# Split-precision path for most u tiles of the mixer input projection, with the vector engine's early order rearranged

A Trainium2 kernel in raw Bass, reviewed for correctness before it was run.

## The reference

~~~python
import math
import jax, jax.numpy as jnp
from jax import lax
import numpy as np
D_MODEL = 1024
BATCH = 1
SEQ = 512
DEPTH = 2
DEC_BATCH = 1
DEC_SEQ = 256
PAST_LEN = 128
N_MEM = 256
EPS = 1e-6
S5_WIDTH = D_MODEL // 2
S5_GROUP = 16
S5_GROUPS = S5_WIDTH // S5_GROUP
S5_STATE = 64
GLA_HEADS = 4
GLA_DV = (D_MODEL // 2) // GLA_HEADS
GLA_DK = GLA_DV // 2
GLA_RANK = 16
GLA_TAU = 16.0
GLA_CHUNK = 64
GLA_QK = GLA_HEADS * GLA_DK
GLA_V = GLA_HEADS * GLA_DV
EV_COLS = S5_WIDTH + 2 * GLA_QK + 2 * GLA_V + 2 * GLA_RANK
EV_SPLITS = (S5_WIDTH, S5_WIDTH + GLA_QK, S5_WIDTH + 2 * GLA_QK,
             S5_WIDTH + 2 * GLA_QK + GLA_V, S5_WIDTH + 2 * GLA_QK + 2 * GLA_V)
DIFF_HEADS = 8
DIFF_DK = 64
DIFF_DV = 2 * DIFF_DK
Q_BLOCK = 128
X_HEADS = 4
X_DH = D_MODEL // X_HEADS
D_FF = 4 * D_MODEL
N_EVEN = (DEPTH + 1) // 2
N_ODD = DEPTH // 2
kernel_name = "hybrid_s5_gla_diffattn_encoder"
def rms_norm(x, g):
    xf = x.astype(jnp.float32)
    y = xf * lax.rsqrt(jnp.mean(xf * xf, axis=-1, keepdims=True) + EPS)
    return (y * g.astype(jnp.float32)).astype(x.dtype)
def alibi_slopes(n_heads):
    return jnp.asarray(2.0 ** (-8.0 * np.arange(1, n_heads + 1, dtype=np.float32) / n_heads), jnp.float32)
def s5_direction(u, lam_re, lam_im, log_step, b_re, b_im, c_re, c_im, reverse):
    f32 = jnp.float32
    lam = lax.complex(lam_re.astype(f32), lam_im.astype(f32))
    step = jnp.exp(log_step.astype(f32))[:, None]
    lam_bar = jnp.exp(lam * step)
    b = lax.complex(b_re.astype(f32), b_im.astype(f32))
    b_bar = ((lam_bar - 1.0) / lam)[..., None] * b
    c = lax.complex(c_re.astype(f32), c_im.astype(f32))
    bu = jnp.einsum('gpc,blgc->blgp', b_bar, u.astype(jnp.complex64))
    a = jnp.broadcast_to(lam_bar, bu.shape)
    def combine(left, right):
        a_l, b_l = left
        a_r, b_r = right
        return a_r * a_l, a_r * b_l + b_r
    _, states = lax.associative_scan(combine, (a, bu), axis=1, reverse=reverse)
    return jnp.einsum('gcp,blgp->blgc', c, states).real
def s5_mixer(u, lam_re, lam_im, log_step, b_re, b_im, c_re, c_im, d, w_glu):
    bsz, L, _ = u.shape
    ug = u.astype(jnp.float32).reshape(bsz, L, S5_GROUPS, S5_GROUP)
    y = (s5_direction(ug, lam_re[0], lam_im[0], log_step[0], b_re[0], b_im[0], c_re[0], c_im[0], False)
         + s5_direction(ug, lam_re[1], lam_im[1], log_step[1], b_re[1], b_im[1], c_re[1], c_im[1], True)
         + d.astype(jnp.float32) * ug)
    y = jax.nn.gelu(y.reshape(bsz, L, S5_WIDTH))
    y = y * jax.nn.sigmoid(y @ w_glu.astype(jnp.float32))
    return y.astype(u.dtype)
def gla_direction(q, k, v, g):
    bsz, L, H, dk = q.shape
    dv = v.shape[-1]
    C = GLA_CHUNK
    n = L // C
    q = q.reshape(bsz, n, C, H, dk)
    k = k.reshape(bsz, n, C, H, dk)
    v = v.reshape(bsz, n, C, H, dv)
    bcum = jnp.cumsum(g.reshape(bsz, n, C, H, dk), axis=2)
    blast = bcum[:, :, -1:]
    bref = bcum[:, :, C // 2 - 1:C // 2]
    q_rel = q * jnp.exp(bcum - bref)
    k_rel = k * jnp.exp(bref - bcum)
    scores = jnp.einsum('bnihd,bnjhd->bnhij', q_rel, k_rel)
    causal_in_chunk = jnp.tril(jnp.ones((C, C), dtype=bool))
    scores = jnp.where(causal_in_chunk, scores, 0.0)
    o_intra = jnp.einsum('bnhij,bnjhe->bnihe', scores, v)
    k_out = k * jnp.exp(blast - bcum)
    chunk_kv = jnp.einsum('bnjhd,bnjhe->bnhde', k_out, v)
    decay = jnp.exp(blast[:, :, 0])
    def step(S, inp):
        dec, kv = inp
        return dec[..., None] * S + kv, S
    S0 = jnp.zeros((bsz, H, dk, dv), jnp.float32)
    _, S_prev = lax.scan(step, S0, (jnp.moveaxis(decay, 1, 0), jnp.moveaxis(chunk_kv, 1, 0)))
    S_prev = jnp.moveaxis(S_prev, 0, 1)
    o_inter = jnp.einsum('bnihd,bnhde->bnihe', q * jnp.exp(bcum), S_prev)
    return (o_intra + o_inter).reshape(bsz, L, H, dv)
def gla_mixer(q, k, v, og, glr, w_gate, b_gate, norm_g):
    f32 = jnp.float32
    bsz, L, _ = q.shape
    qh = q.astype(f32).reshape(bsz, L, GLA_HEADS, GLA_DK) * (GLA_DK ** -0.5)
    kh = k.astype(f32).reshape(bsz, L, GLA_HEADS, GLA_DK)
    vh = v.astype(f32).reshape(bsz, L, GLA_HEADS, GLA_DV)
    lr = glr.astype(f32).reshape(bsz, L, 2, GLA_RANK)
    logit = jnp.einsum('blzr,zrk->blzk', lr, w_gate.astype(f32)) + b_gate.astype(f32)
    g = (jax.nn.log_sigmoid(logit) / GLA_TAU).reshape(bsz, L, 2, GLA_HEADS, GLA_DK)
    flip = lambda t: jnp.flip(t, axis=1)
    o = (gla_direction(qh, kh, vh, g[:, :, 0])
         + flip(gla_direction(flip(qh), flip(kh), flip(vh), flip(g[:, :, 1]))))
    o = rms_norm(o, norm_g).reshape(bsz, L, GLA_V)
    return (o * jax.nn.silu(og.astype(f32))).astype(q.dtype)
def diff_attention(h, w_in, q_norm, k_norm, lq1, lk1, lq2, lk2, sub_norm, lambda_init):
    f32 = jnp.float32
    bsz, L, _ = h.shape
    proj = (h @ w_in).astype(f32)
    q, k, v = jnp.split(proj, 3, axis=-1)
    q = rms_norm(q.reshape(bsz, L, DIFF_HEADS, 2, DIFF_DK), q_norm) * (DIFF_DK ** -0.5)
    k = rms_norm(k.reshape(bsz, L, DIFF_HEADS, 2, DIFF_DK), k_norm)
    v = v.reshape(bsz, L, DIFF_HEADS, DIFF_DV)
    lam = (jnp.exp(jnp.sum(lq1.astype(f32) * lk1.astype(f32)))
           - jnp.exp(jnp.sum(lq2.astype(f32) * lk2.astype(f32))) + lambda_init)
    slopes = alibi_slopes(DIFF_HEADS)[:, None, None]
    nblk = L // Q_BLOCK
    qb = jnp.moveaxis(q.reshape(bsz, nblk, Q_BLOCK, DIFF_HEADS, 2, DIFF_DK), 1, 0)
    kpos = jnp.arange(L, dtype=f32)
    def block(args):
        qblk, i = args
        qpos = (i * Q_BLOCK + jnp.arange(Q_BLOCK)).astype(f32)
        bias = -slopes * jnp.abs(qpos[:, None] - kpos[None, :])
        s = jnp.einsum('bqhzd,bkhzd->bzhqk', qblk, k) + bias[None, None]
        p = jax.nn.softmax(s, axis=-1)
        attn = p[:, 0] - lam * p[:, 1]
        return jnp.einsum('bhqk,bkhe->bqhe', attn, v)
    o = lax.map(block, (qb, jnp.arange(nblk)))
    o = jnp.moveaxis(o, 0, 1).reshape(bsz, L, DIFF_HEADS, DIFF_DV)
    o = rms_norm(o, sub_norm) * (1.0 - lambda_init)
    return o.reshape(bsz, L, DIFF_HEADS * DIFF_DV).astype(h.dtype)
def cross_attention(h, m, w_q, w_kv, w_o, q_norm, k_norm):
    f32 = jnp.float32
    bsz, L, _ = h.shape
    q = rms_norm((h @ w_q).astype(f32).reshape(bsz, L, X_HEADS, X_DH), q_norm) * (X_DH ** -0.5)
    kv = (m @ w_kv).astype(f32).reshape(bsz, m.shape[1], 2, X_HEADS, X_DH)
    k = rms_norm(kv[:, :, 0], k_norm)
    v = kv[:, :, 1]
    p = jax.nn.softmax(jnp.einsum('bqhd,bmhd->bhqm', q, k), axis=-1)
    o = jnp.einsum('bhqm,bmhd->bqhd', p, v).reshape(bsz, L, D_MODEL)
    return o.astype(h.dtype) @ w_o
def trunk(x, mem, p):
    for layer in range(DEPTH):
        h = rms_norm(x, p['norm_mix'][layer])
        if layer % 2 == 0:
            e = layer // 2
            proj = h @ p['ev_w_in'][e]
            u, q, k, v, og, glr = jnp.split(proj, EV_SPLITS, axis=-1)
            y_s5 = s5_mixer(u, p['s5_lambda_re'][e], p['s5_lambda_im'][e], p['s5_log_step'][e],
                            p['s5_b_re'][e], p['s5_b_im'][e], p['s5_c_re'][e], p['s5_c_im'][e],
                            p['s5_d'][e], p['s5_w_glu'][e])
            y_gla = gla_mixer(q, k, v, og, glr, p['gla_w_gate'][e], p['gla_b_gate'][e], p['gla_norm'][e])
            y = jnp.concatenate([y_s5, y_gla], axis=-1).astype(x.dtype) @ p['ev_w_out'][e]
        else:
            o = layer // 2
            lambda_init = 0.8 - 0.6 * math.exp(-0.3 * layer)
            y = diff_attention(h, p['od_w_in'][o], p['diff_q_norm'][o], p['diff_k_norm'][o],
                               p['diff_lambda_q1'][o], p['diff_lambda_k1'][o],
                               p['diff_lambda_q2'][o], p['diff_lambda_k2'][o],
                               p['diff_norm'][o], lambda_init) @ p['od_w_out'][o]
        x = x + y.astype(x.dtype)
        h = rms_norm(x, p['norm_cross'][layer])
        m = rms_norm(mem, p['norm_mem'][layer])
        x = x + cross_attention(h, m, p['x_w_q'][layer], p['x_w_kv'][layer], p['x_w_o'][layer],
                                p['x_q_norm'][layer], p['x_k_norm'][layer]).astype(x.dtype)
        h = rms_norm(x, p['norm_mlp'][layer])
        x = x + (jnp.square(jax.nn.relu(h @ p['mlp_w1'][layer])) @ p['mlp_w2'][layer]).astype(x.dtype)
    return x
def setup_inputs(seed: int = 0) -> dict:
    key = jax.random.key(seed)
    ks = iter(jax.random.split(key, 64))
    f32 = jnp.float32
    nrm = lambda shape, scale: scale * jax.random.normal(next(ks), shape, f32)
    gain = lambda shape: 1.0 + 0.02 * jax.random.normal(next(ks), shape, f32)
    E, O, G, P = N_EVEN, N_ODD, S5_GROUPS, S5_STATE
    n_idx = jnp.arange(P, dtype=f32)
    return {
        'x_prompt': nrm((BATCH, SEQ, D_MODEL), 1.0),
        'x_sample': nrm((DEC_BATCH, DEC_SEQ, D_MODEL), 1.0),
        'mem_prompt': nrm((BATCH, N_MEM, D_MODEL), 1.0),
        'mem_sample': nrm((DEC_BATCH, N_MEM, D_MODEL), 1.0),
        'norm_mix': gain((DEPTH, D_MODEL)),
        'norm_cross': gain((DEPTH, D_MODEL)),
        'norm_mem': gain((DEPTH, D_MODEL)),
        'norm_mlp': gain((DEPTH, D_MODEL)),
        'ev_w_in': nrm((E, D_MODEL, EV_COLS), D_MODEL ** -0.5),
        'ev_w_out': nrm((E, D_MODEL, D_MODEL), D_MODEL ** -0.5),
        's5_lambda_re': -0.5 + nrm((E, 2, G, P), 0.01),
        's5_lambda_im': math.pi * n_idx + nrm((E, 2, G, P), 0.01),
        's5_log_step': jax.random.uniform(next(ks), (E, 2, G), f32, math.log(1e-3), math.log(1e-1)),
        's5_b_re': nrm((E, 2, G, P, S5_GROUP), (2.0 * S5_GROUP) ** -0.5),
        's5_b_im': nrm((E, 2, G, P, S5_GROUP), (2.0 * S5_GROUP) ** -0.5),
        's5_c_re': nrm((E, 2, G, S5_GROUP, P), (2.0 * P) ** -0.5),
        's5_c_im': nrm((E, 2, G, S5_GROUP, P), (2.0 * P) ** -0.5),
        's5_d': nrm((E, G, S5_GROUP), 1.0),
        's5_w_glu': nrm((E, S5_WIDTH, S5_WIDTH), S5_WIDTH ** -0.5),
        'gla_w_gate': nrm((E, 2, GLA_RANK, GLA_QK), GLA_RANK ** -0.5),
        'gla_b_gate': nrm((E, 2, GLA_QK), 0.1),
        'gla_norm': gain((E, GLA_DV)),
        'od_w_in': nrm((O, D_MODEL, 3 * D_MODEL), D_MODEL ** -0.5),
        'od_w_out': nrm((O, D_MODEL, D_MODEL), D_MODEL ** -0.5),
        'diff_q_norm': gain((O, DIFF_DK)),
        'diff_k_norm': gain((O, DIFF_DK)),
        'diff_lambda_q1': nrm((O, DIFF_DK), 0.1),
        'diff_lambda_k1': nrm((O, DIFF_DK), 0.1),
        'diff_lambda_q2': nrm((O, DIFF_DK), 0.1),
        'diff_lambda_k2': nrm((O, DIFF_DK), 0.1),
        'diff_norm': gain((O, DIFF_DV)),
        'x_w_q': nrm((DEPTH, D_MODEL, D_MODEL), D_MODEL ** -0.5),
        'x_w_kv': nrm((DEPTH, D_MODEL, 2 * D_MODEL), D_MODEL ** -0.5),
        'x_w_o': nrm((DEPTH, D_MODEL, D_MODEL), D_MODEL ** -0.5),
        'x_q_norm': gain((DEPTH, X_DH)),
        'x_k_norm': gain((DEPTH, X_DH)),
        'mlp_w1': nrm((DEPTH, D_MODEL, D_FF), D_MODEL ** -0.5),
        'mlp_w2': nrm((DEPTH, D_FF, D_MODEL), D_FF ** -0.5),
    }
def reference(x_prompt, x_sample, mem_prompt, mem_sample, norm_mix, norm_cross, norm_mem, norm_mlp,
              ev_w_in, ev_w_out, s5_lambda_re, s5_lambda_im, s5_log_step, s5_b_re, s5_b_im,
              s5_c_re, s5_c_im, s5_d, s5_w_glu, gla_w_gate, gla_b_gate, gla_norm,
              od_w_in, od_w_out, diff_q_norm, diff_k_norm, diff_lambda_q1, diff_lambda_k1,
              diff_lambda_q2, diff_lambda_k2, diff_norm, x_w_q, x_w_kv, x_w_o, x_q_norm, x_k_norm,
              mlp_w1, mlp_w2):
    params = dict(norm_mix=norm_mix, norm_cross=norm_cross, norm_mem=norm_mem, norm_mlp=norm_mlp,
                  ev_w_in=ev_w_in, ev_w_out=ev_w_out, s5_lambda_re=s5_lambda_re,
                  s5_lambda_im=s5_lambda_im, s5_log_step=s5_log_step, s5_b_re=s5_b_re, s5_b_im=s5_b_im,
                  s5_c_re=s5_c_re, s5_c_im=s5_c_im, s5_d=s5_d, s5_w_glu=s5_w_glu,
                  gla_w_gate=gla_w_gate, gla_b_gate=gla_b_gate, gla_norm=gla_norm,
                  od_w_in=od_w_in, od_w_out=od_w_out, diff_q_norm=diff_q_norm, diff_k_norm=diff_k_norm,
                  diff_lambda_q1=diff_lambda_q1, diff_lambda_k1=diff_lambda_k1,
                  diff_lambda_q2=diff_lambda_q2, diff_lambda_k2=diff_lambda_k2, diff_norm=diff_norm,
                  x_w_q=x_w_q, x_w_kv=x_w_kv, x_w_o=x_w_o, x_q_norm=x_q_norm, x_k_norm=x_k_norm,
                  mlp_w1=mlp_w1, mlp_w2=mlp_w2)
    y_prompt = trunk(x_prompt, mem_prompt, params)
    y_sample = trunk(x_sample, mem_sample, params)
    return (y_prompt, y_sample)
_drawn_inputs = setup_inputs
def setup_inputs(seed=0):
    import zlib
    import numpy as np
    out = dict(_drawn_inputs(seed))
    spreads = {}
    factors = {'norm_cross': 8.0,
     'norm_mem': 8.0,
     's5_lambda_re': 8.0,
     's5_b_re': 3.555,
     's5_b_im': 3.639,
     's5_c_re': 3.57,
     's5_c_im': 3.621,
     'gla_b_gate': 3.125,
     'gla_norm': 6.203,
     'diff_q_norm': 8.0,
     'diff_k_norm': 8.0,
     'diff_lambda_q2': 4.173,
     'diff_norm': 7.661,
     'x_q_norm': 8.0,
     'x_k_norm': 8.0}
    for name, (base, spread) in spreads.items():
        noise = np.random.default_rng([zlib.crc32(name.encode()), seed]).standard_normal(out[name].shape)
        drawn = base * np.exp(spread * noise) if base else spread * noise
        out[name] = __import__('jax').numpy.asarray(drawn.astype(out[name].dtype))
    for name, factor in factors.items():
        out[name] = (out[name] * factor).astype(out[name].dtype)
    return out
~~~

## The kernel before

This version passed the check below.

Parts that the change does not touch are left out, as marked.

~~~python
import math
from collections import deque
from contextlib import ExitStack
from itertools import zip_longest
import numpy as np
import concourse.bass as bass
from concourse import mybir
F32 = mybir.dt.float32
F32R = mybir.dt.float32r
U8 = mybir.dt.uint8
ALU = mybir.AluOpType
ACT = mybir.ActivationFunctionType
AX = mybir.AxisListType
P = 128
D = 1024
KT = D // P
TP, TS = 512, 256
T = TP + TS
TT = T // P
M = 512
DEPTH = 2
FB = 4
NRAW = 5
NT_MIX = 17
EPS = 1e-6
G, NS, GC = 32, 64, 16
SC = 8
NCH = T // SC
GB = 8
NB = G // GB
LAG = 2 * SC - 1
LAGS = (SC - 1) * GC
MEM_AHEAD = 4
Y_STORES = SC
GH, DK, DV, CH = 4, 64, 128, 64
NC12 = T // CH
DH = 8
XH = 4
LAMBDA_INIT = 0.8 - 0.6 * math.exp(-0.3)
DIST = 896
MAGIC = 12582912.0
TWO_PI_HI = 6.28125
TWO_PI_LO = 2 * math.pi - 6.28125
# ... lines 44 to 53 left out
COLS, NPAR = _param_columns()
TAB = {"dist": (0, DIST), "masks": (DIST, 256), "chunkmask": (DIST + 256, 96)}
NTAB = DIST + 256 + 96
WT_ORDER = ["ev", "eo", "kv0", "kv1", "q0", "o0"] + [f"{n}0{fb}" for fb in range(FB) for n in ("up", "dn")] + ["din", "dout", "q1", "o1"] \
    + [f"{n}1{fb}" for fb in range(FB) for n in ("up", "dn")]
KV_ORDER = [i for h in range(4) for i in (2 * h, 2 * h + 1, 8 + 2 * h, 9 + 2 * h)]
WT = {}
for _n in WT_ORDER:
    WT[_n] = sum({"din": 24, "kv0": 16, "kv1": 16, "ev": 17}.get(_p, 8) for _p in WT_ORDER[:WT_ORDER.index(_n)])
class Signal:
    def __init__(self, ctx, nc, name):
        self.sem = ctx.enter_context(nc.semaphore(name))
# ... lines 66 to 96 left out
def build(nc, params, x_in, mem_in, wt_in, wglu_in, wgate_in, bc_in, tab_in, u_dram, y_dram, k_dram, v_dram, qk_dram, vog_dram,
          lr_dram, out):
    ctx = ExitStack()
    with ctx:
        def sb(name, shape, dt=F32, on=ctx):
            return on.enter_context(nc.sbuf_tensor(name, shape, dt))
# ... lines 103 to 107 left out
        ps = ctx.enter_context(nc.psum_tensor("ps", [P, 8, 512], F32))
        def pcol(name, lo=0, n=None):
            a, w = COLS[name]
            return par[:, a + lo:a + lo + (w if n is None else n)]
        ident, ones, ones64 = pcol("ident"), pcol("ones"), pcol("ones64")
        def banks(b, n=T):
            return ps[:, b:b + 2, :].rearrange("p b n -> p (b n)")[:, 0:n]
        dchain = sig("dchain")
        achain = sig("achain")
        dve_chain, act_chain = Chain(dchain), Chain(achain)
        wl_tail = [sig(f"wl{i}") for i in range(NRAW)]
        yd, lr_parked = sig("yd"), sig("lr_parked")
        wh_tail, wr_tail, td_tail = sig("wh"), sig("wr"), sig("td")
        over = ExitStack()
        wlo = sb("wlo", [P, NRAW, KT, P], F32R, on=over)
        over.close()
        wraw = sb("wraw", [P, NRAW, KT, P])
        whi = sb("whi", [P, 4, KT, P], F32R)
        over = ExitStack()
        mix_h = sb("mix_h", [P, KT, T], F32R, on=over)
        mix_l = sb("mix_l", [P, KT, T], F32R, on=over)
        over.close()
        in_hP = sb("in_hP", [P, KT, TP], F32R)
        in_lP = sb("in_lP", [P, KT, TP], F32R)
        def mixer_in():
            NHI = 3
            NT = NT_MIX
            NAT = 4
            fs = ExitStack()
            in_h, in_l = mix_h, mix_l
            mem = sb("mix_mem", [P, KT, TP], on=fs)
            ymem = sb("mix_ymem", [P, TP], on=fs)
            lr = sb("lr", [32, T], on=fs)
            ub = sb("mix_u", [P, 4, T], on=fs)
            sm = sb("s5small", [P, 25, G], on=fs)
            names = ["step", "zr", "zi", "kk", "r", "rh", "sin", "sinh", "cos", "mag", "r8", "lbr", "lbi", "nr", "den", "cr",
                     "ci", "t0", "t1", "t2", "t3", "p2r", "p2i", "p4r", "p4i"]
            S = {n: sm[:, i, :] for i, n in enumerate(names)}
            fine = sb("s5fine", [P, 2, G, 17], on=fs)
            coarse = sb("s5coarse", [P, 2, 6, G], on=fs)
            bbar = sb("bbar", [P, 2, G, GC], on=fs)
            cc = sb("cc", [P, 2, G, GC], on=fs)
            qf = sb("qf", [P, 2, SC, G], on=fs)
            qr = sb("qr", [P, 2, SC, G], on=fs)
            tabs = sb("s5tabs", [P, 2 * (SC + 1) * G + 2 * G * GC], on=fs)
            pw = tabs[:, 0:2 * (SC + 1) * G].rearrange("p (i n g) -> p i n g", i=2, g=G)
            bin_ = tabs[:, 2 * (SC + 1) * G:].rearrange("p (i g c) -> p i g c", i=2, g=G)
            spare2 = [tabs[:, T * i:T * i + T] for i in range(2)]
            dd = sb("dd", [GC, G, GC], on=fs)
            nqi = sb("nqi", [P, SC, G], on=fs)
            chunkmask = sb("chunkmask", [P, NCH], on=fs)
            cl = sb("cl", [P, 2, GB, SC, GC], on=fs)
# ... lines 160 to 235 left out
            def load_weight(eng, n):
                eng.dma_start(wraw[:, n % NRAW, :, :], wt_in[WT["ev"] + n].rearrange("p (k n) -> p k n", k=KT)).then_inc(wl[n % NRAW].sem, 16)
            def load_next(eng, n):
                if n + NRAW < NT:
                    load_weight(eng, n + NRAW)
                else:
                    m = n + NRAW - NT
                    eng.dma_start(wraw[:, n % NRAW, :, :], wt_in[WT["kv0"] + KV_ORDER[m]].rearrange("p (k n) -> p k n", k=KT))\
                        .then_inc(wl_tail[n % NRAW].sem, 16)
            def load_u(sp, b):
                src = u_dram[P * b:P * b + P].rearrange("(g c) s j -> s c g j", c=GC)
                for s in range(SC):
                    sp.dma_start(u2[b % 2][GC * s:GC * s + GC], src[s]).then_inc(ul[b % 2].sem, 16)
            def load_mt(eng, b, lo=0, hi=SC):
                eng.wait_ge(rt_ready.sem, b + 1)
                if b > 0:
# ... lines 252 to 255 left out
            def load_chunks(eng, group):
                for g_, w_, k_, n_ in chunk_at:
                    if g_ == group:
                        eng.dma_start(w_[:, 0:TP * n_].rearrange("p (k t) -> p k t", t=TP),
                                      mem_in[P * k_:P * (k_ + n_)].rearrange("(k p) t -> p k t", p=P)).then_inc(chunk_l[group].sem, 16)
            def store_y(eng, b, lo=0, hi=SC):
                eng.wait_ge(yg_ready.sem, b + 1)
                dst = y_dram[P * b:P * b + P].rearrange("(g c) t j -> t c g j", c=GC)
                for s in range(lo, hi):
                    eng.dma_start(dst[s], g3(yg)[GC * s:GC * s + GC]).then_inc(yd.sem, 16)
            def park(sp, n):
                if n == NT - 1:
                    sp.wait_ge(tf.sem, 2 * NT)
                    sp.dma_start(lr_dram, lr[:, :]).then_inc(lr_parked.sem, 16)
                if n not in parks:
                    return
                if is_v(n):
                    sp.wait_ge(vcopied.sem, n - 7)
                    sp.dma_start(vog_dram[:, 0:4 * T].rearrange("p (j n) -> p j n", n=GH * DV)[:, :, (n - 8) * P:(n - 7) * P],
                                 vst[:, n % 2, :].rearrange("p (j n) -> p j n", n=P)).then_inc(v_parked[n % 2].sem, 16)
                else:
                    sp.wait_ge(tf.sem, 2 * n + 2)
                    dst = qk_dram[:, (n - 4) * T:(n - 3) * T] if n < 8 else vog_dram[:, (n - 8) * T:(n - 7) * T]
                    sp.dma_start(dst, stage[:, n % 3, :]).then_inc(parked[n % 3].sem, 16)
            def pe_tile(pe, n):
                if n < NAT:
                    pe.wait_ge(wl[n % NRAW].sem, 16 * (n // NRAW + 1))
                else:
                    pe.wait_ge(wr.sem, n - NAT + 1)
                if n == NAT:
                    pe.wait_ge(ar.sem, KT)
                m = 32 if n == NT - 1 else P
                for z, (lo, hi) in enumerate(((0, TP), (TP, T))):
                    if n >= 1:
                        pe.wait_ge(tf.sem, 2 * n - 1 + z)
                    for k in range(KT):
                        if n == 0 and z == 0:
                            pe.wait_ge(an.sem, k + 1)
                        if n < NAT:
                            last = nc.tensor.matmul(ps[:, z, 0:hi - lo], wraw[:, n % NRAW, k, :], x[:, k, lo:hi],
                                                    start=(k == 0), stop=(k == KT - 1))
                            continue
                        for j, (w_, x_) in enumerate(((whi[:, n % NHI], in_h), (whi[:, n % NHI], in_l), (wlo[:, n % NRAW], in_h))):
                            last = nc.tensor.matmul(ps[0:m, z, 0:hi - lo], w_[:, k, 0:m], x_[:, k, lo:hi],
                                                    start=(k == 0 and j == 0), stop=(k == KT - 1 and j == 2))
                    last.then_inc(td.sem, 1)
            def pe_zeros():
                w_, x_ = mix_h[:, 0, 0:P], mix_h[:, 1, 0:TP]
                for i in range(33):
                    nc.tensor.matmul(ps[:, 7, :], w_, x_, start=(i == 0), stop=(i == 32))
            def pe_turn_v(pe, n):
                if not is_v(n):
                    return
                pe.wait_ge(tf.sem, 2 * n + 2)
                if n > 8:
                    pe.wait_ge(vcopied.sem, n - 8)
                for j in range(TT):
                    last = nc.tensor.transpose(banks(2)[:, j * P:(j + 1) * P], stage[:, n % 3, j * P:(j + 1) * P], ident)
                last.then_inc(vtile.sem, 1)
            def pe_vt(pe, b):
# ... lines 316 to 353 left out
            def pe_y(pe, b):
# ... lines 355 to 363 left out
                last.then_inc(y_done.sem, 1)
            def high(a, n):
                if n < NAT or n >= NT:
                    return
                a.wait_ge(wl[n % NRAW].sem, 16 * (n // NRAW + 1))
                if n >= NAT + NHI:
                    a.wait_ge(td.sem, 2 * (n - NHI + 1))
                nc.scalar.activation(whi[:, n % NHI, :, :], wraw[:, n % NRAW, :, :], ACT.Copy).then_inc(wh.sem, 1)
            def act_tile(a, n):
                high(a, n + NHI - 1)
                for z, (lo, hi) in enumerate(((0, TP), (TP, T))):
                    a.wait_ge(td.sem, 2 * n + 1 + z)
                    src = ps[:, z, 0:hi - lo]
                    if n < 4:
# ... lines 378 to 408 left out
            def high_tail(a, n):
                s_ = (NT + n) % NRAW
                a.wait_ge(wl_tail[s_].sem, 16)
                nc.scalar.activation(whi[:, (n + 3) % 4, :, :], wraw[:, s_, :, :], ACT.Copy).then_inc(wh_tail.sem, 1)
            def low_tail(v, n):
                s_ = (NT + n) % NRAW
# ... lines 415 to 430 left out
            def act_y(a, b):
# ... lines 432 to 435 left out
                nc.scalar.activation(g3(yg), yp, ACT.Gelu_apprx_tanh).then_inc(yg_ready.sem, 1)
            def low(v, n):
                if n >= NT:
                    return
                v.wait_ge(wh.sem, n - NAT + 1)
                nc.vector.tensor_tensor(wlo[:, n % NRAW, :, :], wraw[:, n % NRAW, :, :], whi[:, n % NHI, :, :].bitcast(F32), ALU.subtract)\
                    .then_inc(wr.sem, 1)
            def v_parts(b):
                spare = stf if b == 0 else ubf
# ... lines 445 to 502 left out
            def dve_states(v, b):
# ... lines 504 to 509 left out
                nc.vector.memset(both[NS:P, :, TP // SC - 1:NCH:NCH - TP // SC], 0.0).then_inc(st_ready.sem, 1)
            def dve_mem_root(v):
                bank, to = ps[:, 4, :], ymem[:, :]
                v.wait_ge(mroot.sem, 1)
# ... lines 514 to 523 left out
            def dve_mem_residue(v, k):
                v.wait_ge(mah.sem, k + 1)
                nc.vector.tensor_tensor(in_lP[:, k, :], mbuf[k % len(mbuf)], in_hP[:, k, :].bitcast(F32), ALU.subtract).then_inc(mar.sem, 1)
            TILES = [(6, 7), (8, 9, 10), (11, 12, 13), (14, 15, 16)]
            with nc.Block() as block:
                @block.sync
                def _(sp):
# ... lines 531 to 549 left out
                    sp.wait_ge(ud.sem, 64)
                    sp.wait_ge(ar.sem, KT)
                    load_u(sp, 0)
                    park(sp, 4)
# ... lines 554 to 622 left out
                def _(a):
                    act_chain.start(a)
                    a.wait_ge(par_l.sem, 16)
                    nc.scalar.activation(S["step"], pcol("lstep"), ACT.Exp).then_inc(p_in.sem, 1)
                    a.wait_ge(p_out.sem, 1)
                    nc.scalar.activation(S["mag"], S["zr"], ACT.Exp)
                    nc.scalar.activation(S["r8"], S["zr"], ACT.Exp, scale=float(SC))
                    nc.scalar.activation(S["sin"], S["r"], ACT.Sin)
                    nc.scalar.activation(S["sinh"], S["r"], ACT.Sin, scale=0.5).then_inc(p_in.sem, 1)
                    nc.scalar.preload_act_table_set("natural_log_exp_and_others")
                    for k in range(KT):
                        if k % 2 == 0:
                            a.wait_ge(xl[k // 2].sem, 16)
                        if k >= 4 and k % 2 == 0:
                            a.wait_ge(acd.sem, k // 2 - 1)
                        nc.scalar.activation(square[k % 4], x[:, k, :], ACT.Square).then_inc(sqd.sem, 1)
                    a.wait_ge(meml.sem, 32)
                    for k in range(2):
                        nc.scalar.activation(early[k], early[k], ACT.Square).then_inc(msq.sem, 1)
                    a.wait_ge(ssum.sem, 1)
                    act_chain(nc.scalar.activation(y0, banks(2), ACT.Ln, bias=pcol("eps"), scale=1.0 / D))
                    nc.scalar.activation(y0, y0, ACT.Exp, scale=-0.5).then_inc(sroot.sem, 1)
                    for k in range(2, KT):
                        nc.scalar.activation(early[k], early[k], ACT.Square).then_inc(msq.sem, 1)
                    a.wait_ge(msum.sem, 1)
                    act_chain(nc.scalar.activation(ymem[:, :], ps[:, 4, :], ACT.Ln, bias=pcol("eps"), scale=1.0 / D))
                    nc.scalar.activation(ymem[:, :], ymem[:, :], ACT.Exp, scale=-0.5).then_inc(mroot.sem, 1)
                    for k in range(KT):
                        a.wait_ge(an.sem, k + 1)
                        nc.scalar.activation(in_h[:, k, :], x[:, k, :], ACT.Copy).then_inc(ah.sem, 1)
                    for n in range(4):
                        act_tile(a, n)
                    act_vt(a, 0)
                    a.wait_ge(ar.sem, KT)
                    a.wait_ge(bc_l.sem, 48)
                    act_dec(a, 0)
                    act_tile(a, 4)
                    act_rt(a, 0)
                    act_tile(a, 5)
                    before = [5]
                    def tile(n):
                        act_tile(a, n)
                        act_v(a, before[0])
                        before[0] = n
                    tile(6)
                    tile(7)
                    act_y(a, 0)
                    for b in range(1, NB):
                        t1, t2, t3 = TILES[b]
                        act_vt(a, b)
                        act_dec(a, b)
                        tile(t1)
                        if b == NB - 1:
                            a.wait_ge(wr.sem, t2 - NAT + 1)
                            load_chunks(a, 0)
                        tile(t2)
# ... lines 679 to 697 left out
                def _(v):
# ... lines 699 to 722 left out
                    tt(S["ci"], S["ci"], S["den"], ALU.mult)
                    for i in range(4):
                        v.wait_ge(sqd.sem, 2 * i + 2)
                        nc.vector.tensor_tensor(pair[i], square[2 * i % 4], square[2 * i % 4 + 1], ALU.add).then_inc(acd.sem, 1)
                    nc.vector.memset(pw[:, 0, 0, :], 1.0)
                    nc.vector.memset(pw[:, 1, 0, :], 0.0)
                    nc.vector.tensor_copy(pw[:, 0, 1, :], S["lbr"])
                    dve_chain(nc.vector.tensor_copy(pw[:, 1, 1, :], S["lbi"]))
                    def quarters(a):
                        return [a[:, i // 2, (i % 2) * 256:(i % 2) * 256 + 8 * G].rearrange("p (n g) -> p n g", g=G) for i in range(4)]
                    def powers(to, n, m, by, small):
                        step_ = [to[:, i, by:by + 1, :].to_broadcast([P, m, G]) for i in range(2)]
                        cmul(to[:, 0, n + 1:n + m + 1, :], to[:, 1, n + 1:n + m + 1, :], to[:, 0, 1:m + 1, :], to[:, 1, 1:m + 1, :],
                             step_[0], step_[1], [q[:, 0:m, :] for q in small])
                    for n in (1, 2, 4):
                        powers(pw, n, n, n, quarters(stage[:, 0:2, :]))
                    v.wait_ge(sroot.sem, 1)
                    bank = banks(2)
                    dve_chain(nc.vector.scalar_tensor_tensor(bank, bank, float(D * EPS), y0, ALU.add, ALU.mult))
                    dve_chain(nc.vector.scalar_tensor_tensor(bank, bank, -0.5 / D, y0, ALU.mult, ALU.mult))
                    dve_chain(nc.vector.scalar_tensor_tensor(y0, bank, 1.5, y0, ALU.add, ALU.mult))
                    for k in range(KT):
                        nc.vector.scalar_tensor_tensor(x[:, k, :], x[:, k, :], pcol("mix0", k, 1), y0, ALU.mult, ALU.mult)\
                            .then_inc(an.sem, 1)
                    for i in range(2):
                        nc.vector.tensor_copy(qf[0:NS, i, :, :], pw[0:NS, i, 1:SC + 1, :])
                        nc.vector.tensor_copy(qf[NS:P, i, ::-1, :], pw[NS:P, i, 1:SC + 1, :])
                        nc.vector.tensor_copy(qr[NS:P, i, :, :], pw[NS:P, i, 0:SC, :])
                        last = nc.vector.tensor_copy(qr[0:NS, i, ::-1, :], pw[0:NS, i, 0:SC, :])
                    dve_chain(last)
                    dve_chain(nc.vector.tensor_scalar(qf[:, 1, :, :], qf[:, 1, :, :], -1.0, None, ALU.mult))
                    v.wait_ge(bc_l.sem, 48)
                    t3 = [sq3[:, 1 + i // 2, (i % 2) * 384:(i % 2) * 384 + 256].rearrange("p (g c) -> p g c", c=GC) for i in range(4)]
                    for h in range(2):
                        gs = slice(16 * h, 16 * h + 16)
                        cmul(bbar[:, 0, gs, :], bbar[:, 1, gs, :], bin_[:, 0, gs, :], bin_[:, 1, gs, :],
                             bc_g(S["cr"][:, gs], GC), bc_g(S["ci"][:, gs], GC), t3)
                    dve_chain(nc.vector.tensor_scalar(nqi[:, :, :], qr[:, 1, :, :], -1.0, None, ALU.mult))
                    dve_mem_root(v)
                    nc.vector.tensor_scalar(cneg[:, :, :], cc[:, 1], -1.0, None, ALU.mult)
                    dve_vv(v, 0)
                    for k in range(KT):
                        v.wait_ge(ah.sem, k + 1)
                        nc.vector.tensor_tensor(in_l[:, k, :], x[:, k, :], in_h[:, k, :].bitcast(F32), ALU.subtract).then_inc(ar.sem, 1)
                    dve_cl(v, 0)
                    low(v, 4)
                    low(v, 5)
                    cmul(S["p2r"], S["p2i"], S["cos"], S["sin"], S["cos"], S["sin"], tmp)
                    cmul(S["p4r"], S["p4i"], S["p2r"], S["p2i"], S["p2r"], S["p2i"], tmp)
                    late = quarters(sq3[:, 1:3, :])
                    for to in (fine[:, :, :, 0], coarse[:, :, 0, :]):
                        nc.vector.memset(to[:, 0, :], 1.0)
                        nc.vector.memset(to[:, 1, :], 0.0)
                    cmul(fine[:, 0, :, 1], fine[:, 1, :, 1], S["p4r"], S["p4i"], S["p4r"], S["p4i"], tmp)
                    grouped = [q.rearrange("p n g -> p (n g)").rearrange("p (g n) -> p g n", n=8) for q in late]
                    for n in (1, 2, 4, 8):
                        by = [fine[:, i, :, n:n + 1].to_broadcast([P, G, n]) for i in range(2)]
                        cmul(fine[:, 0, :, n + 1:2 * n + 1], fine[:, 1, :, n + 1:2 * n + 1], fine[:, 0, :, 1:n + 1], fine[:, 1, :, 1:n + 1],
                             by[0], by[1], [q[:, :, 0:n] for q in grouped])
                    nc.vector.tensor_copy(coarse[:, 0, 1, :], fine[:, 0, :, 16])
                    dve_chain(nc.vector.tensor_copy(coarse[:, 1, 1, :], fine[:, 1, :, 16]))
                    powers(coarse, 1, 1, 1, late)
                    powers(coarse, 2, 2, 2, late)
                    powers(coarse, 4, 1, 4, late)
                    dve_chain(nc.vector.tensor_tensor(dd[:, :, :], pcol("s5d")[0:GC].unsqueeze(2).to_broadcast([GC, G, GC]),
                                                      ident[0:GC, 0:GC].unsqueeze(1).to_broadcast([GC, G, GC]), ALU.mult))
                    dve_rot(v, 0)
                    nc.vector.tensor_scalar(gains[:, 1:2], pcol("dnorm"), 1.0 - LAMBDA_INIT, None, ALU.mult)
                    nc.vector.scalar_tensor_tensor(gains[:, 2:4], pcol("xq0"), 1.0 / 16.0, pcol("xk0"), ALU.mult, ALU.mult)
                    nc.vector.scalar_tensor_tensor(gains[:, 4:6], pcol("xq1"), 1.0 / 16.0, pcol("xk1"), ALU.mult, ALU.mult)
                    for h in range(DH):
                        ins = nc.vector.tensor_scalar(gains[:, 8 + h:9 + h], pcol("dq"), float(64 ** -0.5 * 2.0 ** (h + 1)), None, ALU.mult)
                    dve_chain(ins)
                    dve_rt(v, 0)
                    low(v, 6)
                    dve_input(v, 0)
                    low(v, 7)
# ... lines 800 to 828 left out
        def trunk_tail(mem, ymem, mem_reload):
            NHI = 4
            LO = {"P": 0, "S": TP}
            N = {"P": TP, "S": TS}
            BL = {"P": TP // P, "S": TS // P}
            GI = {"P": 0, "S": 1}
# ... lines 835 to 1055 left out
            FINE, PAIRS, ONES = (1, 2, 3, 4, 6, 8), (2, 4, 6, 8), tuple(range(1, KT + 1))
# ... lines 1057 to 1205 left out
            NT = len(tiles)
# ... lines 1207 to 1214 left out
            def load_weights(sp, n):
                prod, i, m = tiles[n]
                sp.wait_ge(td.sem, n - NRAW + 1)
                sp.dma_start(wraw[:, ws(n), :, :], wt_in[prod.w0 + i].rearrange("p (k n) -> p k n", k=KT)).then_inc(wl[ws(n)].sem, 16)
            def store(sp, m):
# ... lines 1220 to 1238 left out
            def load_kv(eng, g, layer):
# ... lines 1240 to 1243 left out
                eng.dma_start(vm[g], v_dram[layer, GI[g]].rearrange("p (j d) -> p j d", j=2)).then_inc(gs[g]["kvl"].sem, 16)
            def high(a, n):
                a.wait_ge(wl[ws(n)].sem, 16 * (n // NRAW + 1))
                if n >= NHI:
                    a.wait_ge(td.sem, n - NHI + 1)
                nc.scalar.activation(whi[:, (n + 3) % NHI, :, :], wraw[:, ws(n), :, :], ACT.Copy).then_inc(wh.sem, 1)
            def low(v, n):
                v.wait_ge(wh.sem, n + 1)
                nc.vector.tensor_tensor(wlo[:, ws(n), :, :], wraw[:, ws(n), :, :],
                                        whi[:, (n + 3) % NHI, :, :].bitcast(F32), ALU.subtract).then_inc(wr.sem, 1)
            pe_last = [None]
            def pe_bank(pe, s):
# ... lines 1256 to 1258 left out
            def pe_tile(pe, t):
                prod, i, m = t
                pe.wait_ge(wr.sem, m + 1)
                if m >= 2:
                    pe.wait_ge(tf[m % 2].sem, m // 2)
                w_h, w_l = whi[:, (m + 3) % NHI], wlo[:, ws(m)]
                h_, l_ = prod.rhs
                for k in range(KT):
                    if i == 0 and prod.ready is not None:
                        pe.wait_ge(*prod.ready(k))
                    for j, (w_, x_) in enumerate(((w_h, h_), (w_h, l_), (w_l, h_))):
                        last = nc.tensor.matmul(ps[:, m % 2, 0:N[prod.g]], w_[:, k, :], x_[:, k, :],
                                                start=(k == 0 and j == 0), stop=(k == KT - 1 and j == 2))
                last.then_inc(td.sem, 1)
            def pe_post(pe, t):
                prod, i, m = t
# ... lines 1275 to 1422 left out
            def act_tile(a, t):
# ... lines 1424 to 1430 left out
                elif prod.kind == "mem":
                    h, j = i % KT // 2, i % 2
                    a.wait_ge(td.sem, m + 1)
                    if i < KT:
                        if h >= 1:
# ... lines 1436 to 1446 left out
                elif prod.kind == "q":
                    a.wait_ge(td.sem, m + 1)
                    if i >= 2:
                        a.wait_ge(z["tqd"].sem, prod.tq + i // 2)
                    nc.scalar.activation(ring[g][:, i % 2, :], acc_ps, ACT.Square).then_inc(z["sqd"].sem, 1)
                    nc.scalar.activation(qx[g][:, i, :], acc_ps, ACT.Copy).then_inc(tf[b].sem, 1)
                elif prod.kind == "qkv":
                    a.wait_ge(td.sem, m + 1)
                    if 2 <= i < 18:
                        a.wait_ge(z["ssum"].sem, prod.stats[i - 2].sum)
# ... lines 1457 to 1469 left out
                elif prod.kind == "up":
                    a.wait_ge(td.sem, m + 1)
                    act_chain(nc.scalar.activation(acc_ps, acc_ps, ACT.Relu))
                    act_chain(nc.scalar.activation(acc_ps, acc_ps, ACT.Square))
                    nc.scalar.activation(hid_h[g][:, i, :], acc_ps, ACT.Copy).then_inc(z["hx"].sem, 1)
            def act_post(a, t):
# ... lines 1476 to 1478 left out
                if prod.kind == "mem" and i < KT and i % 2 == 1:
                    act_stat(a, prod.stats[i // 2])
            def act_fin(a, nm, lo, hi):
                z = gs[nm.g]
                if lo == 0 and nm.after is not None:
                    a.wait_ge(td.sem, nm.after.last + 1)
                for k in range(lo, hi):
                    a.wait_ge(z["an"].sem, nm.an + k + 1)
                    nc.scalar.activation(in_h[nm.g][:, k, :], ring[nm.g][:, k % 2, :], ACT.Copy).then_inc(z["ah"].sem, 1)
            def act_cross_exp(a, c_, t):
                g = c_.g
# ... lines 1490 to 1518 left out
            def act_diff_copy(a, d_, t):
# ... lines 1520 to 1532 left out
                if d_.last(t - 5):
                    h = (t - 5) // BL[g]
                    a.wait_ge(z["an"].sem, d_.an + h + 1)
                    nc.scalar.activation(in_h[g][:, h, :], ring[g][:, 1, :], ACT.Copy).then_inc(z["ah"].sem, 1)
            def dve_stat(v, s):
                z, bank, to = gs[s.g], ps[:, s.bank, s.lo:s.lo + s.n], s.to[:, 0:s.n]
# ... lines 1539 to 1552 left out
            def dve_tile(v, t):
                prod, i, m = t
                g, z, b = prod.g, gs[prod.g], m % 2
                if prod.kind == "res":
                    if prod.w0 == WT["eo"] and i == 0:
                        v.wait_ge(xl[g].sem, 16)
                    v.wait_ge(td.sem, m + 1)
                    nc.vector.tensor_tensor(x[:, i, cols(g)], ps[:, b, 0:N[g]], x[:, i, cols(g)], ALU.add).then_inc(tf[b].sem, 1)
                    if prod.norm is not None:
# ... lines 1562 to 1564 left out
                elif prod.kind == "qkv" and i < 16:
                    v.wait_ge(z["sqd"].sem, prod.sq + i + 1)
                    nc.vector.tensor_tensor(sq_l[g][:, i % 2, :], ring[g][:, i % 2, :], sq_h[g][:, :].bitcast(F32), ALU.subtract)                        .then_inc(z["sql"].sem, 1)
                elif prod.kind == "mem" and i < KT and i % 2 == 1:
                    v.wait_ge(z["sqd"].sem, prod.sq + i + 1)
# ... lines 1570 to 1574 left out
            def dve_post(v, t):
# ... lines 1576 to 1600 left out
                if prod.kind == "qkv" and i >= 16:
                    v.wait_ge(z["vtr"].sem, prod.vtr + i - 15)
                    nc.vector.tensor_copy(dv[g][:, :, (i - 16) * P:(i - 15) * P], ps[:, 5, 0:N[g]].rearrange("p (b n) -> p b n", n=P))\
                        .then_inc(z["vcp"].sem, 1)
            def dve_apply(v, nm, lo, hi):
                g, z = nm.g, gs[nm.g]
                if lo == 0 and nm.loaded is not None:
                    v.wait_ge(nm.loaded[0].sem, nm.loaded[1])
                for k in range(lo, hi):
                    if k >= 2:
                        v.wait_ge(z["ar"].sem, nm.ar + k - 1)
                    nc.vector.scalar_tensor_tensor(ring[g][:, k % 2, :], nm.src[:, k, :], pcol(nm.gain, k, 1), nm.root[:, :],
                                                   ALU.mult, ALU.mult).then_inc(z["an"].sem, 1)
            def dve_fin(v, nm, lo, hi):
                g, z = nm.g, gs[nm.g]
                for k in range(lo, hi):
                    v.wait_ge(z["ah"].sem, nm.ah + k + 1)
                    nc.vector.tensor_tensor(in_l[g][:, k, :], ring[g][:, k % 2, :], in_h[g][:, k, :].bitcast(F32), ALU.subtract)\
                        .then_inc(z["ar"].sem, 1)
            def dve_cross_prob(v, a, t):
                if 0 <= t - 1 < a.n:
# ... lines 1622 to 1638 left out
            def dve_cross_out(v, a, t):
                g = a.g
                if 0 <= t - 2 < a.n:
# ... lines 1642 to 1648 left out
                    nc.vector.tensor_tensor(in_l[g][:, 2 * h:2 * h + 2, to], src, in_h[g][:, 2 * h:2 * h + 2, to].bitcast(F32),
                                            ALU.subtract).then_inc(ofree.sem, 1)
            def dve_diff_prob(v, d_, t):
                g, z = d_.g, gs[d_.g]
# ... lines 1653 to 1690 left out
            def dve_diff_out(v, d_, t):
                g, z = d_.g, gs[d_.g]
                if d_.last(t - 5):
                    h = (t - 5) // BL[g]
                    v.wait_ge(z["ah"].sem, d_.ah + h + 1)
                    nc.vector.tensor_tensor(in_l[g][:, h, :], ring[g][:, 1, :], in_h[g][:, h, :].bitcast(F32), ALU.subtract)\
                        .then_inc(z["ar"].sem, 1)
            def pe_glu(pe, o, k):
                if k != 0:
# ... lines 1700 to 1725 left out
            def dve_glu(v, o, k):
# ... lines 1727 to 1729 left out
                if o >= 2:
                    v.wait_ge(gs["S"]["ah"].sem, gl["S"].ah + o - 1)
                for to, lo, w in ((gluP[o], 0, TP // SC), (gluS[o % 2], TP // SC, TS // SC)):
                    last = nc.vector.tensor_tensor(to.rearrange("p (j s) -> p s j", s=SC),
# ... lines 1734 to 1889 left out
            def dve_gla_post(v, u, k):
# ... lines 1891 to 1907 left out
                for z in range(2):
# ... lines 1909 to 1911 left out
                    nc.vector.tensor_tensor(to, to, cum[:, 1 - z:C - z, ref], ALU.add)
                    nc.vector.tensor_tensor(c3(u.gate[z]), cum, cum[:, :, ref:ref + 1].to_broadcast([P, C, CH]), ALU.subtract).then_inc(din.sem, 1)
            def act_finish(a, gl_, h, k):
                sqb, sig_, _ = fbuf(gl_.g, h)
# ... lines 1916 to 1935 left out
            def dve_finish(v, gl_, h, k):
# ... lines 1937 to 1944 left out
                nc.vector.tensor_tensor(o, o, sig_, ALU.mult).then_inc(gs["F"]["an"].sem, 1)
            def act_split(a, gl_, lo, hi):
                z = gs[gl_.g]
                for k in range(lo, hi):
                    if k == 0 and gl_.after is not None:
                        a.wait_ge(td.sem, gl_.after.last + 1)
                    if k < 4:
                        a.wait_ge(gld.sem, k + 1)
                    else:
                        a.wait_ge(gs["F"]["an"].sem, gl_.an + k - 3)
                    nc.scalar.activation(in_h[gl_.g][:, k, :], gl_.src(k), ACT.Copy).then_inc(z["ah"].sem, 1)
            def dve_split(v, gl_, lo, hi):
                z = gs[gl_.g]
                for k in range(lo, hi):
                    v.wait_ge(z["ah"].sem, gl_.ah + k + 1)
                    nc.vector.tensor_tensor(in_l[gl_.g][:, k, :], gl_.src(k), in_h[gl_.g][:, k, :].bitcast(F32), ALU.subtract)\
                        .then_inc(z["ar"].sem, 1)
            def load_gates(a, g, n):
                a.wait_ge(ood.sem, n)
# ... lines 1964 to 1969 left out
            def load_x(a):
                a.wait_ge(ood.sem, 4)
                a.wait_ge(gs["S"]["ar"].sem, gl["S"].ar + KT)
                for g in "SP":
                    a.dma_start(x[:, :, cols(g)], x_in.rearrange("(k p) t -> p k t", p=P)[:, :, cols(g)]).then_inc(xl[g].sem, 16)
                a.dma_start(dist[:, :], tab_in[:, TAB["dist"][0]:TAB["dist"][0] + DIST]).then_inc(disl.sem, 16)
            with nc.Block() as block:
# ... lines 1977 to 2031 left out
                def _(a):
# ... lines 2033 to 2036 left out
                    for n_, (t, steps) in enumerate(slots):
# ... lines 2038 to 2062 left out
                        for step in steps:
# ... lines 2064 to 2081 left out
                            elif step[0] == "kvload":
                                if step[3] is None:
                                    a.wait_ge(gs["P"]["ar"].sem, gl["P"].ar + KT)
                                else:
                                    a.wait_ge(outd.sem, step[3].b + step[3].n)
# ... lines 2087 to 2154 left out
def kernel(**inputs):
# ... lines 2156 to 2224 left out
    args = [nc.dram_tensor(k, a.shape, _mybir.dt.from_np(a.dtype), kind="ExternalInput").ap() for k, a in arrays.items()]
    scratch = [nc.dram_tensor(n, (512, SC, NCH), F32, kind="Internal").ap() for n in ("u_scratch", "y_scratch")]
    scratch += [nc.dram_tensor(n, (DEPTH, 2, P, 2048), F32, kind="Internal").ap() for n in ("k_scratch", "v_scratch")]
    scratch += [nc.dram_tensor(n, (P, w_ * T), F32, kind="Internal").ap() for n, w_ in (("qk_scratch", 4), ("vog_scratch", 8))]
    scratch.append(nc.dram_tensor("lr_scratch", (32, T), F32, kind="Internal").ap())
    out = nc.dram_tensor("y_out", (D, T), F32, kind="ExternalOutput").ap()
# ... lines 2231 to 2235 left out
~~~

## The change

Only the first tile of the mixer input projection stays on full fp32 matmuls. Tiles 1 to 3 join the float32r high/low scheme that the later tiles already use, so the tensor engine spends fewer passes on them. The first split tile consumes the input's high parts, then its low parts, then the weight's low part as each becomes ready. The vector engine produces the residues straight after the normalisation, and the memory root, which is needed only later, moves behind the first weight residues.

~~~diff
--- before.py
+++ after.py
@@ -131,9 +131,9 @@
         in_lP = sb("in_lP", [P, KT, TP], F32R)
         def mixer_in():
             NHI = 3
             NT = NT_MIX
-            NAT = 4
+            NAT = 1
             fs = ExitStack()
             in_h, in_l = mix_h, mix_l
             mem = sb("mix_mem", [P, KT, TP], on=fs)
             ymem = sb("mix_ymem", [P, TP], on=fs)
@@ -279,16 +279,27 @@
                     sp.dma_start(dst, stage[:, n % 3, :]).then_inc(parked[n % 3].sem, 16)
             def pe_tile(pe, n):
                 if n < NAT:
                     pe.wait_ge(wl[n % NRAW].sem, 16 * (n // NRAW + 1))
+                elif n > NAT:
+                    pe.wait_ge(wr.sem, n - NAT + 1)
                 else:
-                    pe.wait_ge(wr.sem, n - NAT + 1)
-                if n == NAT:
-                    pe.wait_ge(ar.sem, KT)
+                    pe.wait_ge(wh.sem, 1)
                 m = 32 if n == NT - 1 else P
                 for z, (lo, hi) in enumerate(((0, TP), (TP, T))):
                     if n >= 1:
                         pe.wait_ge(tf.sem, 2 * n - 1 + z)
+                    if n == NAT and z == 0:
+                        for j, (w_, x_) in enumerate(((whi[:, n % NHI], in_h), (whi[:, n % NHI], in_l), (wlo[:, n % NRAW], in_h))):
+                            if j == 2:
+                                pe.wait_ge(wr.sem, 1)
+                            for k in range(KT):
+                                if j < 2:
+                                    pe.wait_ge((ah, ar)[j].sem, k + 1)
+                                last = nc.tensor.matmul(ps[:, z, 0:hi - lo], w_[:, k, :], x_[:, k, lo:hi],
+                                                        start=(j == 0 and k == 0), stop=(j == 2 and k == KT - 1))
+                        last.then_inc(td.sem, 1)
+                        continue
                     for k in range(KT):
                         if n == 0 and z == 0:
                             pe.wait_ge(an.sem, k + 1)
                         if n < NAT:
@@ -646,8 +657,9 @@
                         nc.scalar.activation(early[k], early[k], ACT.Square).then_inc(msq.sem, 1)
                     a.wait_ge(msum.sem, 1)
                     act_chain(nc.scalar.activation(ymem[:, :], ps[:, 4, :], ACT.Ln, bias=pcol("eps"), scale=1.0 / D))
                     nc.scalar.activation(ymem[:, :], ymem[:, :], ACT.Exp, scale=-0.5).then_inc(mroot.sem, 1)
+                    high(a, 1)
                     for k in range(KT):
                         a.wait_ge(an.sem, k + 1)
                         nc.scalar.activation(in_h[:, k, :], x[:, k, :], ACT.Copy).then_inc(ah.sem, 1)
                     for n in range(4):
@@ -743,8 +755,13 @@
                     dve_chain(nc.vector.scalar_tensor_tensor(y0, bank, 1.5, y0, ALU.add, ALU.mult))
                     for k in range(KT):
                         nc.vector.scalar_tensor_tensor(x[:, k, :], x[:, k, :], pcol("mix0", k, 1), y0, ALU.mult, ALU.mult)\
                             .then_inc(an.sem, 1)
+                    for k in range(KT):
+                        v.wait_ge(ah.sem, k + 1)
+                        nc.vector.tensor_tensor(in_l[:, k, :], x[:, k, :], in_h[:, k, :].bitcast(F32), ALU.subtract).then_inc(ar.sem, 1)
+                    low(v, 1)
+                    low(v, 2)
                     for i in range(2):
                         nc.vector.tensor_copy(qf[0:NS, i, :, :], pw[0:NS, i, 1:SC + 1, :])
                         nc.vector.tensor_copy(qf[NS:P, i, ::-1, :], pw[NS:P, i, 1:SC + 1, :])
                         nc.vector.tensor_copy(qr[NS:P, i, :, :], pw[NS:P, i, 0:SC, :])
@@ -757,17 +774,15 @@
                         gs = slice(16 * h, 16 * h + 16)
                         cmul(bbar[:, 0, gs, :], bbar[:, 1, gs, :], bin_[:, 0, gs, :], bin_[:, 1, gs, :],
                              bc_g(S["cr"][:, gs], GC), bc_g(S["ci"][:, gs], GC), t3)
                     dve_chain(nc.vector.tensor_scalar(nqi[:, :, :], qr[:, 1, :, :], -1.0, None, ALU.mult))
-                    dve_mem_root(v)
                     nc.vector.tensor_scalar(cneg[:, :, :], cc[:, 1], -1.0, None, ALU.mult)
+                    low(v, 3)
                     dve_vv(v, 0)
-                    for k in range(KT):
-                        v.wait_ge(ah.sem, k + 1)
-                        nc.vector.tensor_tensor(in_l[:, k, :], x[:, k, :], in_h[:, k, :].bitcast(F32), ALU.subtract).then_inc(ar.sem, 1)
                     dve_cl(v, 0)
                     low(v, 4)
                     low(v, 5)
+                    dve_mem_root(v)
                     cmul(S["p2r"], S["p2i"], S["cos"], S["sin"], S["cos"], S["sin"], tmp)
                     cmul(S["p4r"], S["p4i"], S["p2r"], S["p2i"], S["p2r"], S["p2i"], tmp)
                     late = quarters(sq3[:, 1:3, :])
                     for to in (fine[:, :, :, 0], coarse[:, :, 0, :]):
~~~

## The check

The check is the build for the chip, then a run in the instruction-level simulator with its race detector on. The run must end, and the outputs must be finite and agree with the reference within bounds. The ways it can end:

A. it passes
B. a data race: two accesses to the same memory (SBUF, PSUM or DRAM) that nothing orders, a PSUM bank conflict among them
C. a semaphore race: a wait that different increments can meet, or an increment or clear that is not ordered with a wait and can change what the wait sees
D. deadlock or hang: instructions wait on each other for ever, whether the build finds the cycle, the simulator stops, or the run times out
E. NaN or inf turns up in an output or on the way
F. wrong values: finite, but they differ from the reference by more than the check allows
G. a read of memory that was never written or still holds another tile's data, or an access out of bounds
H. the build refuses the kernel: no space, an operand or instruction that the hardware rules do not allow, or a check of the builder such as low-precision accumulation
I. the chip stops the program with an error

## The review, before the run

**Counts with NAT = 1.** `high(a, 1)` gives wh = 1. `act_tile(0..3)` then calls high(2), high(3), high(4), high(5), so wh = n for weight n. This matches `v.wait_ge(wh.sem, n - NAT + 1)`.
- DVE runs low(1), (2), (3), (4), (5), so wr = n, which PE waits for with `n - NAT + 1`.
- The visible chunk load uses `t2 - NAT + 1`, so it follows the constant.

**Slots of whi.** Tiles 1, 2, 3 use slots 1, 2, 0. high(4) reuses slot 1 and waits td ≥ 4, the end of tile 1. high(5) waits td ≥ 6. Safe.

**wraw and wlo.** They share one address, because `over` is closed before wraw is allocated. low(n) therefore works in place.
- PE no longer reads wraw[1..3] as fp32. ACT's read of the slot ends before wh rises. Safe.

**Tile 1 on PE.** z = 0 waits tf ≥ 1, ah k+1, ar k+1 and wr 1. `start` is set once at j = 0, k = 0, and `stop` once at j = 2, k = 7. One td increment is issued before `continue`.
- z = 1 takes the ordinary loop with everything already ready. Safe.

**mix_l written earlier.** mix_l spans bytes 24576 to 49152 from the start of mix_h. in_hP and in_lP take 32768 bytes from that start, so mix_mem begins inside mix_l.
- If the memory squares `early` lie in mix_mem, the order still holds. PE raises msum, ACT waits for it before the ah loop, and DVE waits `ah.sem, k + 1` before each in_l write.
- The t3 scratch is in sq3[1:3]. The old code already used that memory (`late`) while in_l was live, so they are disjoint.

**x.** DVE reads x again only after an → ACT → ah. load_u(0) still waits ud 64 and ar KT. Safe.

**Deadlock.** low(2) needs high(2) at the head of act_tile(0). low(3) needs act_tile(1), hence td 2. low(5) needs td 6, hence tile 2, hence wr 2. No cycle appears in the visible code. A hidden PE loop written with NAT instead of 4 would break this, but the ACT side uses a literal `range(4)`.

**Numerics.** Tiles 1 to 3 get the three-product split that later tiles already pass with.

**PSUM bank 4 deserves the least trust.** dve_mem_root takes `ps[:, 4, :]` as its operand, with only `v.wait_ge(mroot.sem, 1)` in front.
- Before the change it preceded `dve_vv(v, 0)`. Any PE work released by dve_vv was therefore ordered after the bank 4 accesses by DVE program order.
- Now it follows dve_vv(0), dve_cl(0), low(4) and low(5).
- low(5) waits only for wh 5, which follows td 6. That says nothing about pe_vt(0) or the lag products that use `cl`.

The bodies of pe_vt and the lag stage are not shown, so their banks must be inferred.
- The states sit on partitions in bbar and qr, so vt looks like 2 × 8 transposes of 128 columns. That is 2048 fp32 columns, or four banks.
- Tiles hold banks 0 and 1, and `banks(2)` serves the V transposes. The natural home is banks 4 to 7.
- If they sit side by side, the lag products, 8 groups × 15 lags × 16 = 1920 columns, would also need about four banks.

PE may then overwrite bank 4 once dve_vv(0) signals, while DVE has not yet read the memory's sum of squares. ACT's read is covered by program order, since act_tile(0) follows the mroot step. The DVE read is not. The Trainium skill's PSUM page also makes two engines on one bank and quadrant at once an error.

The suspicion closes only if pe_vt avoids bank 4 or comes after a PE wait on something that follows dve_mem_root's bank 4 accesses. No visible line shows either.

Chances: A 38%, B 48%, C 1%, D 4%, E 2%, F 4%, G 1%, H 1%, I 1%.

Forecast: B

## The result

The version failed with a data race.

~~~text
PsumBankConflict: PSUM bank conflict (core 0): PE WRITE(ps) and the earlier DVE WRITE(ps) both use PSUM bank 4, partitions 0-31, and nothing orders them: the earlier instruction is DVE instruction #109 and engine PE is only synchronized with DVE instructions through #100. Two engines may not access one 2048-byte PSUM bank within the same 32-partition quadrant at the same time, reads included and whether or not their bytes overlap (here partitions 0-127 on DVE and 0-127 on PE): the bank is one single-ported RAM per partition and the hardware does not arbitrate. On trn2 the NEFF runs to completion and NRT reports TRAINIUM_NC_ERROR_TYPE_PSUM_COLLISION (NRT_EXEC_COMPLETED_WITH_ERR, code 1004), a colliding read can return corrupted data and a colliding Activation or DVE write is mostly dropped; measured for every pairing of a PE write, an Activation read or write and a DVE read or write in one block, clean across quadrants and across banks. Order the two with a semaphore wait, or put them on different banks. (neuron-cc's scheduler fences such pairs, in a pass concourse does not run; Tile serializes the accesses to each PSUM bank.)
Prior Instruction I-2302 : DVE TensorScalarPtr wait:S[m_memroot]>=1 out=[dt.float32@ps_set+2048:[[4096, 128], [1, 512]]] in=[dt.float32@ps_set+2048:[[4096, 128], [1, 512]], 0.001024, dt.float32@mix_ymem_set:[[512, 128], [1, 512]]] op0=AluOpType.add reverse0=False op1=AluOpType.mult reverse1=False apply_transpose=False is_tensor_scalar_addr=False is_scalar_tensor_tensor=True is_tensor_tensor_scan=False negate_second_output=False  update:S[dchain]++1
Current Instruction I-479 :  PE Matmult wait:S[m_tv]>=2 out=[dt.float32@ps_set+2048:[[4096, 128], [1, 128]]] in=[dt.float32@par_set+214:[[598, 128], [1, 128]], dt.float32@vv_set+1024:[[2048, 128], [1, 128]]] start_tensor_calc=True stop_tensor_calc=False is_transpose=True tile_size=(128, 128) tile_position=(0, 0) 
~~~

## The repair

A later version passed the same check. Against the failing version:

~~~diff
--- before.py
+++ after.py
@@ -770,24 +770,24 @@
                     dve_chain(nc.vector.tensor_scalar(qf[:, 1, :, :], qf[:, 1, :, :], -1.0, None, ALU.mult))
                     v.wait_ge(bc_l.sem, 48)
                     t3 = [sq3[:, 1 + i // 2, (i % 2) * 384:(i % 2) * 384 + 256].rearrange("p (g c) -> p g c", c=GC) for i in range(4)]
                     for h in range(2):
                         gs = slice(16 * h, 16 * h + 16)
                         cmul(bbar[:, 0, gs, :], bbar[:, 1, gs, :], bin_[:, 0, gs, :], bin_[:, 1, gs, :],
                              bc_g(S["cr"][:, gs], GC), bc_g(S["ci"][:, gs], GC), t3)
                     dve_chain(nc.vector.tensor_scalar(nqi[:, :, :], qr[:, 1, :, :], -1.0, None, ALU.mult))
                     nc.vector.tensor_scalar(cneg[:, :, :], cc[:, 1], -1.0, None, ALU.mult)
+                    dve_mem_root(v)
                     low(v, 3)
                     dve_vv(v, 0)
                     dve_cl(v, 0)
                     low(v, 4)
                     low(v, 5)
-                    dve_mem_root(v)
                     cmul(S["p2r"], S["p2i"], S["cos"], S["sin"], S["cos"], S["sin"], tmp)
                     cmul(S["p4r"], S["p4i"], S["p2r"], S["p2i"], S["p2r"], S["p2i"], tmp)
                     late = quarters(sq3[:, 1:3, :])
                     for to in (fine[:, :, :, 0], coarse[:, :, 0, :]):
                         nc.vector.memset(to[:, 0, :], 1.0)
                         nc.vector.memset(to[:, 1, :], 0.0)
                     cmul(fine[:, 0, :, 1], fine[:, 1, :, 1], S["p4r"], S["p4i"], S["p4r"], S["p4i"], tmp)
                     grouped = [q.rearrange("p n g -> p (n g)").rearrange("p (g n) -> p g n", n=8) for q in late]
                     for n in (1, 2, 4, 8):
~~~

## Which parts matter

Each of these was run through the same check:

- only the part of the repair at lines 779 to 779 (from `low(v, 3)`) of the failing version: failed with a data race ("PsumBankConflict: PSUM bank conflict (core 0): DVE READ(ps) and the earlier PE WRITE(ps) both use PSUM bank 4, partitions 0-31, and nothing orders them: the earlier instruction is PE instruction #233 and engine DVE is only synchronized with PE instructions through #161. Two engines may not access one 2048-byte PSUM bank within the same 32-partition quadrant at the same time, reads included and whether or not their bytes overlap (here partitions 0-127 on PE and 0-127 on DVE): the bank is one single-ported RAM per partition and the hardware does not arbitr")
- only the part of the repair at lines 784 to 784 (from `dve_mem_root(v)`) of the failing version: passed the check

## Why

**The fault.** The change moves `dve_mem_root(v)` from before `dve_vv(v, 0)` to after `low(v, 5)`. Its first line takes `bank, to = ps[:, 4, :], ymem[:, :]`, so it works in PSUM bank 4. The only wait shown in it is `v.wait_ge(mroot.sem, 1)`, which orders it after ACT's root and after nothing that PE does later.

The tool's prior instruction is from that function. It is DVE #109, waits `S[m_memroot]>=1`, adds 0.001024 (which is `D * EPS`) and multiplies by `mix_ymem`, in place at `ps_set+2048`. A row of `ps` is 4096 elements and a bank is 512, so element 2048 is bank 4, column 0.

The current instruction is a PE transpose into the same bank. It reads 128 columns of `vv` from element 1024 and waits `S[m_tv]>=2`. The bodies of `dve_vv` and `pe_vt` are left out. The buffer's name and the wait fit PE transposing the tables that `dve_vv(v, 0)` has just written.

**The order of events.**
1. In the old order DVE ran `dve_mem_root(v)` and then `dve_vv(v, 0)`. A PE instruction released by the latter therefore also came after the bank 4 work.
2. In the changed order DVE releases PE first and then runs `dve_cl(v, 0)`, `low(v, 4)`, `low(v, 5)` and the root.
3. PE is therefore synchronised with DVE only through #100, while the root's instruction is #109.
4. In the other direction, the last wait before the root is `low(v, 5)` on wh ≥ 5. high(5) is issued by `act_tile(a, 3)` after td ≥ 6, the end of tile 2. That does not order DVE against the transposes.

Neither engine waits for the other's access to bank 4, so either may touch it first. Both orders were seen. The failing version had DVE first and PE second. The run of the repair's insertion alone had PE write first and DVE read second.

**The repair.** It deletes the late call and inserts one before `low(v, 3)`, ahead of `dve_vv(v, 0)`. This is a real cure: DVE program order and the existing `m_tv` signal again put the bank 4 work before the transposes, with no new semaphore.

The runs of parts divide the work:
- **Insertion only:** the root runs twice and the late call still races. This part alone removes nothing.
- **Deletion only:** the check passes although `dve_mem_root(v)` is not called there at all. Deleting the late call is what removes the conflict.

Deletion alone should not be read as the better fix. It takes out the work that the function does. ACT's own `Ln`/`Exp` root stays in `ymem`, and the run shows only that the outputs stay within the check's bounds without the vector step. By the shape of the matching code for `y0`, that step is a correction of the root; most of the function's body is left out. The insertion puts this step back.

**Lines not at fault.** `NAT = 1`, the tile 1 loop in `pe_tile`, `high(a, 1)`, the earlier residues and `low(v, 1)` to `low(v, 3)` are unchanged in the version that passes.

**Not settled.** The full bank layout of `pe_vt` is not shown, nor how much accuracy the vector step buys. Keeping the late call and adding a PE wait on its completion would also order the two engines; not run.

## On a chip

Yes, it could do harm: the Trainium skill's PSUM page says two engines on one bank and quadrant at once raise `PSUM_COLLISION`, the run ends with status 1004, colliding reads return wrong data and colliding writes are mostly dropped. Even without an exact collision, a transpose that lands first replaces sums of squares that the root reads, which follows from the code and the insertion-only run. Whether the two overlap in time on a chip is not shown.

## The review in hindsight

The review named the cause and chose the right letter. The deciding step was to compare the place of `dve_mem_root(v)` before and after the change: "Any PE work released by dve_vv was therefore ordered after the bank 4 accesses by DVE program order." It then checked that the waits now in front, up to wh 5 and so td 6, say nothing about `pe_vt(0)`.

One detail, the direction of the overlap, was looser than the conclusion; the guess of banks fits the message. It guessed "banks 4 to 7" for the transposes. The message shows `vv` element 1024, the middle of a 2048-element row, going to the start of bank 4, which lies in that range. Its figure of four banks in all fits too.

Besides the rule on two engines at once, it spelled out one direction, PE overwriting before DVE reads. The failing run met the other one, with the DVE access first. The missing order covers both.

## What to carry to other kernels

When a call moves later in an engine's program, list the semaphore increments it moves past. Each of them may have been the release that ordered another engine after it, and that order is lost without any wait being edited. For PSUM, check by whole bank and quadrant, reads included. When one part of a repair passes alone, check whether it ordered the work or merely removed it.
